# A change to a kernel

A Trainium2 kernel in Tile. Each change is traced through the code before it is run; then its result is given, and at the end why.

## The inputs

From the reference program:

~~~python
D_MODEL = 1024
BATCH = 1
SEQ = 512
DEPTH = 1
GRID_W = 64
CTX_LEN = 256
RET_HEADS = 4
RET_DK = 128
RET_DV = 128
RET_CHUNK = 128
WIN_HEADS = 8
WIN_KV_HEADS = 2
WIN_HEAD_DIM = 64
WINDOW = 128
WIN_BLOCK = 128
NA_HEADS = 8
NA_HEAD_DIM = 64
NA_ROWS_MAX = 8
NA_COLS = 16
N_EXPERTS = 16
EXPERT_HIDDEN = 1024
CAPACITY_FACTOR = 2
N_BRANCHES = 3
N_MOD = 6
ROPE_BASE = 10000.0
EPS = 1e-6
NEG_INF = -1e30
RET_QK = RET_HEADS * RET_DK
RET_V = RET_HEADS * RET_DV
WIN_Q = WIN_HEADS * WIN_HEAD_DIM
WIN_KV = WIN_KV_HEADS * WIN_HEAD_DIM
NA_W = NA_HEADS * NA_HEAD_DIM
IN_SPLITS = (('q_r', RET_QK), ('k_r', RET_QK), ('v_r', RET_V), ('g_r', RET_V),
             ('q_w', WIN_Q), ('k_w', WIN_KV), ('v_w', WIN_KV),
             ('q_n', NA_W), ('k_n', NA_W), ('v_n', NA_W),
             ('gates', N_BRANCHES * D_MODEL))
IN_COLS = 2 * RET_QK + 2 * RET_V + WIN_Q + 2 * WIN_KV + 3 * NA_W + N_BRANCHES * D_MODEL
KV_NAMES = ('k_r', 'v_r', 'k_w', 'v_w', 'k_n', 'v_n')
def setup_inputs(seed=0):
    out = dict(first_inputs(seed))
    for name, value in second_inputs(seed + 1).items():
        if name != "x":
            out[name + "_2"] = value
    return out
def setup_inputs(seed=0):
    import zlib
    import numpy as np
    out = dict(_drawn_inputs(seed))
    spreads = {}
    factors = {'b_mod': 2.985,
     'g_mix': 7.649,
     'g_ffn': 7.759,
     'ret_gn': 8.0,
     'win_sink': 8.0,
     'na_rpb': 8.0,
     'mla_q_norm_2': 8.0,
     'mla_kv_norm_2': 6.026,
     'gla_af_b_2': 5.416,
     'gla_ab_b_2': 5.725,
     'pool_scale_2': 4.481,
     'gla_af_w2_2': 3.973,
     'gla_ab_w2_2': 3.941,
     'gla_norm_2': 4.794}
    for name, (base, spread) in spreads.items():
        noise = np.random.default_rng([zlib.crc32(name.encode()), seed]).standard_normal(out[name].shape)
        drawn = base * np.exp(spread * noise) if base else spread * noise
        out[name] = jnp.asarray(drawn.astype(out[name].dtype))
    for name, factor in factors.items():
        out[name] = (out[name] * factor).astype(out[name].dtype)
    return out
~~~

## The kernel

This version passes the check below. Parts that the changes do not touch are left out, as marked.

~~~python
import itertools
import numpy as np
import concourse.bass as bass
from concourse import mybir
F32 = mybir.dt.float32
F32R = mybir.dt.float32r
U32 = mybir.dt.uint32
AF = mybir.ActivationFunctionType
ALU = mybir.AluOpType
AX = mybir.AxisListType
PSUM = bass.MemoryType.PSUM
D = 1024
# ... lines 13 to 124 left out
    at = 0
# ... lines 126 to 157 left out
def _prep2(f, o):
# ... lines 159 to 161 left out
    for l in range(2):
# ... lines 163 to 188 left out
                                       _cols(f["pool_scale_2"][l]), _cols(f["gla_norm_2"][l])], axis=1)
# ... lines 190 to 195 stand in the diff
            next(g)
        except StopIteration as e:
            return e.value
class Fill:
    def __init__(s):
        s.q, s.debt = [], 0.0
    def add(s, *gens):
        s.q += gens
    def step(s, cost):
        s.debt += cost
        while s.debt > 0 and s.q:
            try:
                s.debt -= next(s.q[0])
            except StopIteration:
                s.q.pop(0)
        if not s.q:
            s.debt = 0.0
    def flush(s):
        for g in s.q:
            drain(g)
        s.q = []
        s.debt = 0.0
def alt(main, extra, n=1, tail=True):
    for c in main:
        yield c
        for _ in range(n):
            c = next(extra, None)
            if c is not None:
                yield c
    if tail:
        yield from extra
def pace(main, extra, every):
    due = 0.0
    for c in main:
        yield c
        due += c
        while due >= every:
            due -= every
# ... lines 234 to 239 stand in the diff
            c = next(main)
        except StopIteration as e:
# ... lines 242 to 254 stand in the diff
        return s.tc.keep_in_program_order(ins)
    def uid(s, p):
        s.n += 1
        return f"{p}{s.n}"
    def tag(s, tag):
        p, tags = next(w for w in (s.where2, s.where, s.base) if tag in w[1])
        return s.tag(tags[tag]) if isinstance(tags[tag], str) else (p, tag) + tags[tag]
    def T(s, dt=F32, nm="t", tag="t", extra=0):
        p, tag, n, w = s.tag(tag)
        return p.tile([128, w], dt, name=s.uid(nm), tag=tag, bufs=n)[:, :w // 128 * 128 + extra]
    def TT(s, w, nm, tag):
        t = s.T(F32R, nm, tag)
        if s.tag(tag)[3] >= 2 * w:
            return [t[:, :w], t[:, w:2 * w]]
        return [t[:, :w], s.T(F32R, nm, tag)[:, :w]]
    def S(s, nm="s"):
        return s.sp.tile([128, 8], F32, name=s.uid(nm), tag="s8", bufs=16)
    def P1(s, tag, w=512):
        return s.pp.tile([128, w], F32, name=s.uid("ps"), tag=tag, bufs=PS[tag])
# ... lines 274 to 287 left out
        t = pool.tile(list(s.d[name].shape), F32, name=s.uid("pc"))
        s.load(t, s.d[name])
        return t
    def load(s, dst, src):
        s.nc.gpsimd.dma_start(dst, src)
    def dram(s, shape):
        return s.dp.tile(shape, F32, name=s.uid("dram"))
    def sub(s, out, a, b):
        s.nc.vector.tensor_tensor(out, a, b, ALU.subtract)
    def split(s, src, hi, lo, late=False):
        i = s.nc.scalar.copy(hi, src)
        if late:
            s.late(i)
        s.sub(lo, src, hi.bitcast(F32))
        return hi, lo
    def mm3(s, out, a, b, start, stop):
        t = s.nc.tensor
        t.matmul(out, a[0], b[0], start=start, stop=False)
        t.matmul(out, a[0], b[1], start=False, stop=False)
        t.matmul(out, a[1], b[0], start=False, stop=stop)
# ... lines 308 to 315 left out
        ps = s.mm()
# ... lines 317 to 342 left out
        ps = s.mm() if ps is None else ps
# ... lines 344 to 370 left out
        ps = s.at()
# ... lines 372 to 384 left out
    def sqrow(s, ps, x, w, k, tag="t"):
# ... lines 386 to 389 left out
    def turned(s, ps, m, n, tag="t"):
# ... lines 391 to 405 left out
    def sqadd(s, acc, x, width, tag="t", scale=1.0):
# ... lines 407 to 412 left out
    def sqsum(s, tiles, width, tag="t"):
        acc = None
        for t in tiles:
            acc = s.sqadd(acc, t, width, tag)
# ... lines 417 to 434 left out
    def gate_silu(s, ps, n, tag="pj"):
# ... lines 436 to 510 left out
        st = s.S("st")
# ... lines 512 to 556 left out
    def log_sigmoid_tiny(s, x, w):
        nc = s.nc
        A = lambda nm: s.cp.tile([128, w], F32, name=s.uid(nm))
# ... lines 560 to 583 left out
    def ret_strips(s, h):
# ... lines 585 to 587 left out
        g = s.rp.tile([128, 896], F32, name=s.uid("G"), tag="G", bufs=1)
# ... lines 589 to 591 left out
        for q in (slice(0, 512), slice(512, 896)):
            w = q.stop - q.start
            u = s.T(nm="gt")[:, :w]
            nc.vector.tensor_scalar(u, dl[:, q], s.lg[:, h:h + 1], v(0), ALU.mult, ALU.add)
            nc.vector.tensor_tensor(g[:, q], g[:, q], u, ALU.min)
        for q in (slice(0, 512), slice(512, 640)):
            u = s.T(nm="gt")[:, :q.stop - q.start]
            nc.scalar.activation(u, dl[:, q], AF.Exp, scale=v(1), bias=v(4))
            nc.vector.tensor_tensor(cg[:, q], cg[:, q], u, ALU.add)
# ... lines 601 to 606 stand in the diff
        st.update(q=q, k=k, kc=kc, gs=gs, v=v, vc=vc)
        for j in range(2):
            for n, (dst, off) in enumerate(((q, 0), (k, 2))):
# ... lines 610 to 612 left out
                dst.append(s.split(t, *s.TT(512, "qk", "pj")))
                yield 5.2
        for j in range(2):
            kt = s.T(F32R, "kc", "pj")
            ps = s.proj(win[c0 + 2 + j], s.hc, 256)
            kc.append(s.split(ps[:, :256], kt[:, :256], kt[:, 256:]))
            yield 2.6
        def put(dst, nm):
            def f(t, ps):
                if t % 2 == 0:
                    f.t = s.T(nm=nm, tag="pj")
# ... lines 624 to 628 left out
        yield from s.vproj(src, s.hx, 512, put(v, "v"))
        yield from s.vproj(src, s.hc, 256, put(vc, "vc"))
        for j in range(2):
# ... lines 632 to 637 stand in the diff
            g, cg = s.ret_strips(h)
            y = s.at()
            av = None
            for a in range(6):
# ... lines 642 to 650 left out
                A = s.T(nm="A")
# ... lines 652 to 670 left out
            nc.vector.tensor_tensor(ys, ys, st["gs"][j], ALU.mult)
# ... lines 672 to 677 stand in the diff
        ps = s.proj(win[16], s.hx)
        kf = s.T(nm="kf")
        s.rope(ps, s.wcos, s.wsin, 32, kf)
        for g in range(2):
            a, b = s.TT(512, "kw", "pj")
# ... lines 683 to 685 left out
        ps = s.proj(win[16], s.hc, 256)
        for g in range(2):
            a = s.T(F32R, "cw", "pj")
# ... lines 689 to 702 left out
    def win_q(s, i, st):
        ps = s.proj(s.d["win"][18 + i], s.hx)
        t = s.T(nm="qf")
        s.rope(ps, s.wcos, s.wsin, 32, t)
        Q = []
# ... lines 708 to 713 left out
    def pipe(s, items):
# ... lines 715 to 721 left out
            last = (rest, p)
# ... lines 723 to 728 stand in the diff
        K, C, V = st["K"][g], st["C"][g], st["V"]
        def step(qt):
            loc = [t for t in (qt - 1, qt, qt + 1) if 0 <= t < 4]
            keys = [4, 5] + loc
            n = 128 * len(keys)
            k0 = loc[0] * 128
            qs = slice(qt * 128, qt * 128 + 128)
            def score():
                pr = []
                sc2 = s.sc()
                for e in range(2):
                    hd = 2 * i + e
                    sc = sc2[:, 768 * e:768 * e + n]
                    lq = st[f"Q{i}"][e][:, qs]
                    m = 512 if e == 0 else n
                    for a, b, src, o in ((0, 256, C, 0), (256, m, K, k0), (m, n, K, k0 + 256)):
                        if a < b:
                            for j in range(2):
                                nc.tensor.matmul(sc[:, a:b], lq, src[j][:, o:o + b - a], start=j == 0, stop=j == 1)
                    for m, t in enumerate(loc):
                        o = slice(256 + 128 * m, 384 + 128 * m)
                        if t != qt:
                            nc.vector.tensor_tensor(sc[:, o], sc[:, o], s.wtri[t > qt], ALU.add)
                    pr.append(s.softmax(sc, n, 0.125, (s.nsink[:, hd:hd + 1], s.const("sink")[:, hd:hd + 1])))
                return pr
            def rest(pr):
                pts = [s.transposed(p, n) for p in pr]
                yp = s.pv(pts, [[V[t][:, 64 * g:64 * g + 64]] * 2 for t in keys])
                s.split(yp[:, 0:128], Yt[0][:, qs], Yt[1][:, qs])
            return score, rest, 1.2
# ... lines 759 to 764 stand in the diff
        for pr in range(2):
            Q, K, C, nb = [], [], [], []
            cq = c0 + 4 * pr
            ps = s.proj(win[cq], hq, out=lambda p: p.rearrange("p (b r c) -> p b r c", b=4, r=8))
            for b in range(2):
                a = s.T(F32R, "qn", "pj")
# ... lines 771 to 779 left out
            pc = s.proj(win[cq + 1], s.hc, 256)
# ... lines 781 to 785 left out
            if pr == 0:
                v, vc, VB = [], [], []
# ... lines 788 to 796 left out
                yield from s.vproj(src, s.hx, 512, put(v, "vn", "t"))
                for b in range(4):
                    t = s.T(nm="vb", tag="pj")
# ... lines 800 to 804 left out
                yield from s.vproj(src, s.hc, 256, put(vc, "vcn", "pj"))
# ... lines 806 to 811 stand in the diff
        nb = []
        for e in range(2):
            t = s.np.tile([128, 3, 256], F32, name=s.uid("nab"), tag="nab", bufs=3)
            s.load(t, s.d["nab"][4 * hf + 2 * pr + e].rearrange("v q k -> q v k"))
            nb.append(t)
        Yt = s.TT(512, "yn", "y")
        def step(b):
            def score():
                p = []
                sc2 = s.sc()
                for e in range(2):
                    sc = sc2[:, 1024 * e:1024 * e + 512]
                    lq = Q[e][:, b * 128:b * 128 + 128]
                    for n in range(2):
                        nc.tensor.matmul(sc[:, 0:256], lq, K[e][n][:, :, _NA_W0[b]:_NA_W0[b] + 32],
                                         start=n == 0, stop=n == 1)
                    for n in range(2):
                        nc.tensor.matmul(sc[:, 256:512], lq, C[e][n], start=n == 0, stop=n == 1)
                    nc.vector.tensor_tensor(sc[:, 0:256], sc[:, 0:256], nb[e][:, (0, 1, 1, 2)[b], :], ALU.add)
                    p.append(s.softmax(sc, 512, 1.0))
                return p
            def rest(p):
                pts = [s.transposed(x, 512) for x in p]
                c = [(2 * pr + e) * 64 for e in range(2)]
                vs = [[VB[b][:, i * 256 + x:i * 256 + x + 64] for x in c] for i in range(2)]
                vs += [[vc[i][:, x:x + 64] for x in c] for i in range(2)]
                yp = s.pv(pts, vs)
                hi, lo = [x.rearrange("p (r c) -> p r c", r=8)[:, :, 16 * b:16 * b + 16] for x in Yt]
                s.split(yp[:, 0:128].rearrange("p (r c) -> p r c", r=8), hi, lo)
            return score, rest, 1.1
        yield from s.pipe(step(b) for b in range(4))
# ... lines 843 to 852 left out
    def loadx(s, name, width, tag):
        tiles = []
        if width == 512:
            for k in range(8):
                t = s.T(nm="x", tag=tag)
                s.nc.sync.dma_start(t, s.d[name][:, k, :])
                tiles.append(t)
        else:
            for k in range(0, 8, 2):
                t = s.T(nm="c", tag=tag)
                s.nc.sync.dma_start(t.rearrange("p (k n) -> p k n", k=2), s.d[name][:, k:k + 2, :])
                tiles += [t[:, 0:256], t[:, 256:512]]
# ... lines 865 to 870 stand in the diff
        bm = s.const("bmod")
        x = s.loadx("xT", 512, "pj")
        rx = s.rstd_sb(s.sqsum(x, 512), D, 512)
        with s.pool("bigA") as big:
            s.nbig = 7
            drain(s.modblock(sc, s.d["wmod0"], 2048, mod, bm, 0, big))
# ... lines 877 to 882 stand in the diff
        wg = s.d["win"][34:58]
        G = lambda a, b: s.gates(wg, s.hx, 512, gd, range(a, b))
        R = [{}, {}]
        Y = []
        with s.pool("rp") as s.rp, s.pool("mr") as mr:
# ... lines 888 to 890 left out
            mods = itertools.chain(s.modblock(sc, s.d["wmod1"], 2048, mod, bm, 16, mr, bk[0]),
                                   s.modblock(sc, s.d["wmod2"], 2048, mod, bm, 32, mr, bk[1]),
                                   s.mods2(1, M[1], mr, bk[2]), s.mods2g(1, M[1], mr, bk[0]))
# ... lines 894 to 904 left out
            drain(pace(g, mods, PACE[0]))
# ... lines 906 to 911 left out
            drain(mods)
        W = {}
        YW = []
        with s.pool("wdp") as wdp:
# ... lines 916 to 920 left out
            drain(s.win_kv(W))
            drain(s.win_q(0, W))
            for i in range(4):
                if i < 3:
                    fill.q.insert(0, s.win_q(i + 1, W))
                if i == 0:
# ... lines 927 to 932 stand in the diff
            N = [{}, {}]
            YN = []
            s.ffd = s.dram([512, D])
            z = s.T(nm="z")
            nc.vector.memset(z, 0.0)
            for t in range(4):
                for g in range(2):
                    s.load(s.ffd[t * 128:t * 128 + 128, g * 512:g * 512 + 512], z)
            drain(s.na_proj(0, N[0]))
            fill.add(s.merge(1, YW, s.d["wbr"], gd, md, 512), s.na_proj(1, N[1]), G(16, 24))
            weave(s.na_attn(0, 0, N[0], YN), fill, 1.5)
            weave(s.na_attn(0, 1, N[0], YN), fill, 2.5)
            while fill.q and 0 not in N[1]:
                fill.step(5)
            weave(s.na_attn(1, 0, N[1], YN), fill, 1.5)
# ... lines 948 to 955 stand in the diff
        mods = itertools.chain(s.mods2(0, M[0], big), s.mods2g(0, M[0], big))
        drain(alt(s.merge(2, YN, s.d["wbr"], gd, md, 512, hl), mods, 1, False))
        s.A2 = s.cp.tile([128, 8], F32, name="A2")
# ... lines 959 to 964 stand in the diff
            x += [t[:, 0:512], t[:, 512:1024]]
        for k in range(8):
            s.load(x[k], s.d["xT"][:, k, :])
        acc = [None]
        def put(c, ps):
            nc.vector.scalar_tensor_tensor(x[c], ps, m2h[:, c:c + 1], x[c], ALU.mult, ALU.add)
            s.load(xd[c], x[c])
            acc[0] = s.sqadd(acc[0], x[c], 512)
        drain(alt(s.outproj(hl, s.d["wout"], 512, put), mods, 2))
        return x, s.rstd_c(acc[0], D, 512)
    def router(s, h2):
# ... lines 976 to 987 left out
        A = lambda nm, w=64: s.cp.tile([128, w], F32, name=s.uid(nm))
        v4 = lambda t: t.rearrange("p (t e) -> p t e", t=4)
        aff, st, lo = A("aff"), A("rst", 8), A("lo")
# ... lines 991 to 1004 left out
    def topk(s):
        nc, wk = s.nc, s.wk
        A = lambda nm, w=64: s.cp.tile([128, w], F32, name=s.uid(nm))
# ... lines 1008 to 1020 left out
        for e in range(2):
            r = slice(64 * e, 64 * e + 64)
# ... lines 1023 to 1026 left out
            nc.vector.tensor_copy(s.idxl[r], po[r, 30 + e:31 + e])
# ... lines 1028 to 1033 stand in the diff
        yield 3.0
# ... lines 1035 to 1040 left out
        yield from s.router(h2)
        s.h2d = s.dram([512, D])
        for t in range(4):
# ... lines 1044 to 1050 left out
                nc.scalar.dma_start(s.h2d[t * 128:t * 128 + 128, g * 512:g * 512 + 512], o)
# ... lines 1052 to 1057 stand in the diff
            if s.pre:
                s.pre -= 1
                w = s.early.tile([128, 1024], F32, name=s.uid("we"), tag="early", bufs=NEARLY)
            else:
                w = s.big.tile([128, 1024], F32, name=s.uid("we"), tag="wbig", bufs=s.nbig)
            nc.sync.dma_start(w, wx[p, i][:, h * 1024:h * 1024 + 1024])
            return w
        def group(p, c0, stat, ps, kh):
            for h in range(2):
                ws = [chunk(p, c0 + e, h) for e in range(2)]
# ... lines 1068 to 1089 left out
        for p in range(8):
# ... lines 1091 to 1106 left out
            for f in range(2):
                G = s.mm()
# ... lines 1109 to 1141 left out
    def sums(s):
        s.last, s.f = [], []
        it = s.T(nm="iota", tag="t5")
        s.load(it, s.d["iota"])
        s.place = s.T(F32R, "oh", "t5")
        s.nc.vector.tensor_scalar(s.place, it, s.idxl, None, ALU.is_equal)
        for t in range(4):
            o = s.T(nm="fo", tag="u")
# ... lines 1150 to 1155 stand in the diff
            t = s.T(nm="x", tag="fx")
            nc.sync.dma_start(t, xd[k])
# ... lines 1158 to 1163 left out
        ps = s.mm()
# ... lines 1165 to 1183 left out
    def ffn_store(s, x, r1, xd):
# ... lines 1185 to 1187 left out
        for k in range(8):
            o = s.T(nm="xo")
# ... lines 1190 to 1195 stand in the diff
        A = s.cp.tile([128, 2, 8], F32, name=f"A2{l}")
# ... lines 1197 to 1201 left out
        M.update(S=m, A=A, q=vec[:, 0:2], kv=vec[:, 2:3], ps=h[:, 0:4], gla=h[:, 4:5])
    def mods2g(s, l, M, big, ps=None):
        m = M["S"]
        yield from s.modblock(s.sc2, s.d[f"mw{l}b"], 1024, m, s.const(f"mb{l}"), 16, big, ps)
        M["G"] = G = s.cp.tile([128, 2, 8], F32, name=f"G2{l}")
        for v in range(2):
            s.nc.vector.tensor_tensor(G[:, v, :], m[:, v, 16:24], s.const(f"post{l}"), ALU.mult)
    def rmsn(s, tiles, n, dim, g, new):
        pb = s.rstd_b(s.sqsum([t[:, :n] for t in tiles], n), dim, n)
        res = []
        for k, t in enumerate(tiles):
            s.nc.vector.scalar_tensor_tensor(t[:, :n], t[:, :n], g[:, k:k + 1], pb[:, :n], ALU.mult, ALU.mult)
# ... lines 1214 to 1219 stand in the diff
        nc.scalar.copy(kv[:, :n], ps[:, :n])
        yield 5.2 * n / 512
        keep = (lambda nm: [s.kp.tile([128, 256], F32R, name=s.uid(nm), tag=nm, bufs=2) for _ in range(2)]) if n == 256 \
            else (lambda nm: s.TT(n, nm, "pj"))
        kvn = s.rmsn([kv], n, 128, M["kv"], lambda: keep("kvn"))[0]
        uk = []
        for q in range(2):
            t = s.T(nm="uk", tag="t5")
            s.load(t, s.d[f"ukv{l}"][:, q * 512:q * 512 + 512])
            uk.append(t)
        ps = s.proj(s.d[f"win{l}"][1], h, n)
        af = s.T(nm="af", tag="pj")[0:33, :n]
        nc.scalar.copy(af[0:32], ps[0:32, :n])
        nc.vector.memset(af[32:33], 1.0)
        kr = s.T(nm="krf")[:, :n]
        krs = keep("kr")
        r, r2 = slice(64, 96), slice(96, 128)
        if rope:
            t2 = s.T(nm="kr2")[:, :n]
            nc.vector.tensor_tensor(kr[r], ps[r, :n], s.const("ropem")[r, :n], ALU.mult)
            nc.vector.tensor_tensor(t2[r], ps[r2, :n], s.const("ropem")[r2, :n], ALU.mult)
            nc.vector.tensor_tensor(kr[r], kr[r], t2[r], ALU.add)
        else:
            nc.scalar.copy(kr[r], ps[r, :n])
        s.split(kr[r], krs[0][r], krs[1][r])
        yield 5.2 * n / 512
        ws = []
        for t in uk:
            ws.append(s.split(t, *s.TT(512, "ukv", "pj5"), late=LATE))
        V = []
        for t in range(n // 128):
            ps = s.mm()
            s.mm3(ps, [x[:, t * 128:t * 128 + 128] for x in kvn], ws[1], True, True)
            v = s.kp.tile([128, 512], F32, name=s.uid("vc"), tag="vc", bufs=2) if n == 256 else s.T(nm="mv", tag="pj5")
            nc.scalar.copy(v, ps)
            V.append(v)
            yield 0.7
        st.update(kvn=kvn, kr=krs, uk=ws[0], V=V, af=af)
    def mla_keys(s, hp, n, st):
        nc = s.nc
        ps = s.mm()
        s.mm3(ps[:, :n], [x[:, hp * 128:hp * 128 + 128] for x in st["uk"]], st["kvn"], True, True)
        r = slice(64, 96)
        K = []
        for e in range(2):
            kh, kl = s.TT(n, "kx", "kc" if n == 256 else "pj")
            s.split(ps[64 * e:64 * e + 64, :n], kh[0:64], kl[0:64])
            nc.scalar.copy(kh[r], st["kr"][0][r].bitcast(F32))
            nc.vector.tensor_copy(kl[r], st["kr"][1][r].bitcast(F32))
# ... lines 1269 to 1274 stand in the diff
            t = s.T(nm="qz")
            s.nc.scalar.copy(t[:, :n], ps[:, :n])
            qz.append(t)
# ... lines 1278 to 1283 stand in the diff
        nk = 128 * len(vs[0])
        f = n / 512
        X = [{} for _ in range(4)]
        def prep(hp):
            x = X[hp]
            t = s.T(nm="uq", tag="t5") if n == 256 else None
            if n == 256:
                s.load(t, s.d[f"uq{l}"][:, hp * 512:hp * 512 + 512])
            x["gs"] = s.gate_silu(s.proj(s.d[f"win{l}"][12 + hp], h, n), n)
# ... lines 1293 to 1319 left out
        def step(hp, qt):
            x = X[hp]
            qs = slice(qt * 128, qt * 128 + 128)
            def score():
                pr = []
                sc2 = s.sc()
                for e in range(2):
                    sc = sc2[:, 768 * e:768 * e + nk]
                    lq = [q[:, qs] for q in x["Q"][e]]
                    o = 512 * (1 - e) if st else 0
                    s.mm3(sc[:, o:o + 256], lq, [k[0:96] for k in x["KC"][e]], True, True)
                    if st:
                        o = 256 * e
                        s.mm3(sc[:, o:o + 512], lq, [k[0:96] for k in x["KX"][e]], True, True)
                    pr.append(s.softmax(sc, nk, 96.0 ** -0.5))
                return pr
            def rest(pr):
                if qt == 0:
                    x["ys"] = s.T(nm="ym")
                pts = [s.transposed(p, nk) for p in pr]
                yp = s.pv(pts, [[v[:, (2 * hp + e) * 64:(2 * hp + e) * 64 + 64] for e, v in enumerate(vv)]
                                for vv in zip(*vs)])
                nc.vector.scalar_tensor_tensor(x["ys"][:, qs], yp[:, 0:128], 0.5, x["gs"][:, qs], ALU.mult, ALU.mult)
                if qt == n // 128 - 1:
                    Y.append(s.split(x["ys"][:, :n], *s.TT(n, "ym", "y")))
            return score, rest
# ... lines 1346 to 1348 left out
        for hp in range(4):
            nx = prep(hp + 1) if hp < 3 else iter(())
            for qt in range(nt):
# ... lines 1352 to 1354 left out
                for _ in range(4 // nt):
                    c = next(nx, None)
# ... lines 1357 to 1363 left out
                yield c
# ... lines 1365 to 1370 stand in the diff
        for g, wd in enumerate(W_POOL):
            load = lambda pw: s.load(pw[:, 0:128], s.d[f"ukv{l}"][:, 1024 + g * 128:1152 + g * 128])
            if n == 256:
                pw = s.T(nm="pw")
                load(pw)
            ps = s.proj(win[16 + g], h, n)
            z = s.T(nm="pz", extra=16)
# ... lines 1378 to 1397 left out
            nc.vector.scalar_tensor_tensor(a, pm[:, :n], M["ps"][:, g:g + 1], gs, ALU.mult, ALU.mult)
            Y.append(s.split(a, *s.TT(n, "yp", "y")))
            yield 6.0 * n / 512
    def level_masks(s):
        if "lvm8" not in s.cache:
            m = s.cp.tile([128, 5, 32], mybir.dt.uint8, name="lvm8")
            t = s.T(nm="lvm", tag="t5")[:, :160].rearrange("p (l j) -> p l j", j=32)
            s.load(t, s.d["lvm"])
            s.nc.vector.tensor_copy(m, t)
# ... lines 1407 to 1412 stand in the diff
            s.level_masks()
        win = s.d[f"win{l}"]
        V = [s.T(nm="gv", tag="pj5") for _ in range(nch)]
        for hf in range(2):
            yield from s.vproj(win[8 + 2 * hf:10 + 2 * hf], h, n,
                               lambda t, ps: nc.scalar.copy(V[t][:, hf * 256:hf * 256 + 256], ps))
        kt, qf = [], []
        for j in range(2):
            ps = s.proj(win[4 + j], h, n)
            kt.append(s.T(nm="gk", tag="pj"))
# ... lines 1423 to 1432 left out
        for c in range(nch):
            pz = s.at()
            nc.tensor.matmul(pz, af[:, c * 128:c * 128 + 128], w33[0:33], start=True, stop=True)
            t, z = s.T(nm="la", tag="pj5"), s.T(nm="zm", tag="t5")
# ... lines 1437 to 1441 left out
            la.append(t)
# ... lines 1443 to 1448 stand in the diff
        F, B = slice(0, 64), slice(64, 128)
        ident = s.const("ident")
        v3 = lambda t: t[:, :n].rearrange("p (c j) -> p c j", j=128)
        ch = lambda c: slice(c * 128, c * 128 + 128)
        qt = {}
        if outputs:
            for b in LEVELS[2:]:
                qt[b] = s.T(nm="ql", tag="pj")
                nc.vector.memset(qt[b], 0.0)
        H = [{} for _ in range(4)]
        def pre(hd):
# ... lines 1460 to 1465 left out
            pc = s.at()
# ... lines 1467 to 1559 left out
        def states_d(hd):
# ... lines 1561 to 1563 left out
            X["vh"] = [v[:, hd * 128:hd * 128 + 128] for v in V]
            for c in range(nch):
                nc.tensor.matmul(pd[:, ch(c)], X["kk"][:, ch(c)], X["vh"][c], start=True, stop=True)
            sx = s.T(nm="st", tag="pj")
            f = s.kp.tile([128, 128], F32, name=s.uid("fin"), tag="fin", bufs=4) if s0 is None else None
            for r, order in ((F, list(range(nch))), (B, list(range(nch))[::-1])):
                for i, c in enumerate(order):
                    if i == 0:
                        if s0 is None:
                            nc.vector.memset(sx[r, ch(c)], 0.0)
                        else:
                            nc.vector.tensor_copy(sx[r, ch(c)], s0[hd][r])
                    if i + 1 < nch:
                        o = sx[r, ch(order[i + 1])]
                    elif s0 is None:
                        o = f[r]
                    else:
                        continue
                    nc.vector.scalar_tensor_tensor(o, sx[r, ch(c)], dec[r, c:c + 1], pd[r, ch(c)], ALU.mult, ALU.add)
            fin.append(f)
            X["sx"] = sx
        def query(hd):
            X = H[hd]
            qx = s.T(nm="qx")
# ... lines 1588 to 1590 left out
        def out_a(hd):
            X = H[hd]
            py = s.at()
            for c in range(nch):
                nc.tensor.matmul(py[:, ch(c)], X["sx"][:, ch(c)], X["qx"][:, ch(c)], start=True, stop=False)
                nc.tensor.matmul(py[:, ch(c)], X["vh"][c], X["acc"][:, ch(c)], start=False, stop=True)
# ... lines 1597 to 1604 left out
            nc.vector.scalar_tensor_tensor(ys[:, :n], ys[:, :n], M["gla"], pb[:, :n], ALU.mult, ALU.mult)
# ... lines 1606 to 1624 left out
        for hd in range(4):
# ... lines 1626 to 1654 left out
            yield 1.7 * k
# ... lines 1656 to 1661 stand in the diff
        def put(c, ps):
            t = s.T(nm="o", tag="pj")[:, :n]
            nc.scalar.activation(t, ps, AF.Copy, scale=0.5)
# ... lines 1665 to 1670 stand in the diff
        for c in range(8):
            x = s.T(nm="xr")[:, :n]
            s.load(x, xs(c))
            nc.vector.scalar_tensor_tensor(o[c], o[c], M["G"][:, v, c:c + 1], rb, ALU.mult, ALU.mult)
# ... lines 1675 to 1678 left out
            yield 1.2
# ... lines 1680 to 1685 stand in the diff
            if s.tag("pj")[3] == 512:
                t = s.T(nm="c", tag="pj")
                t = [t[:, 0:256], t[:, 256:512]]
            else:
                t = [s.T(nm="c", tag="pj") for _ in range(2)]
            for j in range(2):
                s.load(t[j], s.d["cT2"][:, k + j, :] if l == 0 else cd[k + j])
                acc = s.sqadd(acc, t[j], 256)
            cx += t
            yield 0.6 if l else 2.5
        rb = s.rstd_sb(acc, D, 256)
        yield 3.0
        hc = s.normmod(cx, 256, M["A"][:, 1, :], M["S"][:, 1, 0:8], lambda: s.TT(256, "hc", "hc"), rb)
        yield 3.0
        if l == 0:
            md, Y = [], []
            gates = s.d[f"win{l}"][28:52]
            yield from s.poolb(l, M, hc, 256, Y)
            yield from s.merge_g(1, Y, s.d[f"wbr{l}"], gates, hc, md, 256)
        st = {}
        yield from s.mla_kv(l, M, hc, 256, False, st)
        C.update(st, fin=[])
        G = {}
        if l:
            yield from s.gla_proj(l, M, hc, 256, st["af"], False, G)
            yield from s.gla(l, M, hc, 256, G, None, False, C["fin"], None)
            return
        qn = yield from s.mla_q(l, M, hc, 256)
        Y = []
        yield from s.mla(l, M, hc, 256, C, None, qn, False, Y)
        YG = []
        yield from s.gla_proj(l, M, hc, 256, st["af"], True, G)
        yield from s.gla(l, M, hc, 256, G, None, True, C["fin"], YG)
        yield from s.merge_g(0, Y, s.d[f"wbr{l}"], gates, hc, md, 256)
        yield from s.merge_g(2, YG, s.d[f"wbr{l}"], gates, hc, md, 256)
# ... lines 1721 to 1726 stand in the diff
            rb = s.T(nm="rb")
            nc.scalar.copy(rb, s.bcast(rr))
            a = s.cp.tile([128, 8], F32, name="Ag")
            nc.vector.tensor_tensor(a, M["A"][:, 0, :], s.const("gfin"), ALU.mult)
        else:
            rb, a = s.T(nm="rb"), M["A"][:, 0, :]
            nc.scalar.copy(rb, s.bcast(s.rstd_col(s.turned(acc, 1, 512)[0], D, 4)))
        fill.step(5.0)
        hx = s.normmod(x, 512, a, M["S"][:, 0, 0:8], lambda: s.TT(512, "hx", "hx"), rb)
        fill.step(5.0)
        if l == 0:
            s.ffn_store(x, r1, xd)
            done()
# ... lines 1740 to 1751 stand in the diff
        G = {}
        YM, YP, YG = [], [], []
        with s.pool(s.uid("mp")) as p:
            s.where2 = (p, TAGS_M)
# ... lines 1756 to 1761 stand in the diff
        with s.pool(s.uid("gp")) as p:
# ... lines 1763 to 1773 stand in the diff
    return {a: b if isinstance(b, (tuple, str)) else (b, w) for a, b in k.items()}
PACE = (2, 2.5, 2.5)
NEARLY = 20
NPRE = 44
# ... lines 1778 to 1799 stand in the diff
        k.sp = pool("sp")
# ... lines 1801 to 1803 left out
        M, C = [{}, {}], [{}, {}]
        xd, cd = k.dram([8, 128, 512]), k.dram([8, 128, 256])
# ... lines 1806 to 1810 left out
        k.kp = pool("kp")
        fill = Fill()
# ... lines 1813 to 1815 left out
        ex = k.experts()
        with k.pool("tpR") as k.early:
            k.where = (k.early, TAGS_R)
            drain(k.ffn_start(x, r))
            while k.pre:
                next(ex)
        with k.pool("tpB") as tp:
            k.where = (tp, TAGS_C)
            k.wq = tc.nc.sync
            fill.add(k.ctx2(0, M[0], cd, C[0]))
            weave(ex, fill, RATIO_E)
# ... lines 1827 to 1832 stand in the diff
        k.wq = tc.nc.sync
        with k.pool("tpX") as tp:
            k.where = (tp, TAGS_X)
            p = k.xstart(0, M[0], C[0], x, acc, xd, fill, big.close)
            f = k.xrest(0, M[0], C[0], *p, xd, None, fill)
            with k.pool("c1") as c1:
                k.where2 = (c1, TAGS_1)
                fill.add(k.ctx2(1, M[1], cd, C[1]))
                x, acc = weave(f, fill, 0.3)
                p = k.xstart(1, M[1], C[1], x, acc, xd, fill)
            k.where2 = (None, {})
            drain(k.xrest(1, M[1], C[1], *p, xd, out, fill))
def kernel(**inputs):
    import concourse.bacc as _bacc
    import concourse.tile as _tile
    from concourse.bass_utils import run_bass_kernel_spmd as _run
# ... lines 1849 to 1853 left out
    with _tile.TileContext(nc) as tc:
        body(tc, d, out)
# ... lines 1856 to 1858 stand in the diff
~~~

## The check

Each version is built for the chip and then run in the instruction-level simulator with its race detector on. The run must end, and the outputs must be finite and agree with the reference within bounds. A version can fail by a data race, a semaphore race, a deadlock, NaN or inf, wrong values, a read of memory that it has not written, or a refusal by the build. The simulator fills memory that was never written with NaN and refuses most reads of bytes that still belong to an earlier tile. Tile gives a tile its slot at its first write; tiles of one tag take their slots in the order in which the code first writes them, while other ready work may be reordered; a deadlock over slots is found when the kernel is built.

## Change 1, to the kernel above

~~~diff
--- before.py
+++ after.py
@@ -190,6 +190,7 @@
         o[f"wbr{l}"] = np.concatenate([_tiles(f[n][l]) for n in
                                        ("w_branch_mla_2", "w_branch_pool_2", "w_branch_gla_2")])
         o[f"wout{l}"] = _tiles(f["w_out_2"][l])
+MARKS = []
 def drain(g):
     while True:
         try:
@@ -234,6 +235,16 @@
             c = next(extra, None)
             if c is not None:
                 yield c
+def shared(gens, extra, n):
+    while gens:
+        for c in gens[0]:
+            yield c
+            for _ in range(n):
+                c = next(extra, None)
+                if c is not None:
+                    yield c
+        gens.pop(0)
+    yield from extra
 def weave(main, fill, ratio):
     while True:
         try:
@@ -242,13 +253,15 @@
             return e.value
         fill.step(c * ratio)
 class Kern:
-    def __init__(s, tc, ctx, d, out):
-        s.tc, s.nc, s.d, s.out, s.ctx = tc, tc.nc, d, out, ctx
+    def __init__(s, tc, ctx, d, out, dbg=None):
+        s.tc, s.nc, s.d, s.out, s.dbg, s.ctx = tc, tc.nc, d, out, dbg or {}, ctx
         s.n = 0
         s.cache = {}
         s.nflip = 0
         s.where2 = (None, {})
         s.wq = s.nc.sync
+    def mark(s, label):
+        MARKS.append((s.nc.next_id(), label))
     def pool(s, name, **k):
         return s.tc.tile_pool(name=name, bufs=1, reuse_waits="tile", **k)
     def late(s, ins):
@@ -601,6 +614,7 @@
         nc.scalar.activation(g, g, AF.Exp)
         return g, cg
     def ret_proj(s, hp, st):
+        s.mark(f"retp{hp}")
         nc = s.nc
         win, c0 = s.d["win"], 8 * hp
         q, k, kc, gs, v, vc = [], [], [], [], [], []
@@ -632,6 +646,7 @@
             gs.append(s.gate_silu(s.proj(win[c0 + 6 + j], s.hx), 512))
             yield 5.2
     def ret_attn(s, hp, st, Y):
+        s.mark(f"reta{hp}")
         nc = s.nc
         for j in range(2):
             h = 2 * hp + j
@@ -672,6 +687,7 @@
             Y.append(s.split(ys, *s.TT(512, "y", "y")))
             yield 0.9
     def win_kv(s, st):
+        s.mark("winkv")
         nc, win = s.nc, s.d["win"]
         K, C, V = [], [], []
         st.update(K=K, C=C, V=V)
@@ -723,6 +739,7 @@
         last[0](last[1])
         yield 1.5 * c
     def win_attn(s, i, st, Y):
+        s.mark("wina")
         nc = s.nc
         g = i // 2
         Yt = s.TT(512, "yw", "y")
@@ -759,6 +776,7 @@
         yield from s.pipe(step(qt) for qt in range(4))
         Y.append(Yt)
     def na_proj(s, hf, st):
+        s.mark(f"nap{hf}")
         nc, win = s.nc, s.d["win"]
         c0 = 22 + 6 * hf
         hq = [[x.rearrange("p (r b c) -> p b r c", r=8, b=4) for x in h] for h in s.hx]
@@ -806,6 +824,7 @@
                 st.update(VB=VB, vc=vc)
             st[pr] = (Q, K, C)
     def na_attn(s, hf, pr, st, Y):
+        s.mark("naa")
         nc = s.nc
         Q, K, C = st[pr]
         VB, vc = st["VB"], st["vc"]
@@ -865,6 +884,7 @@
         return tiles
     def block1_mixer(s, xd, M, ctx2):
         nc = s.nc
+        s.mark("mods1")
         sc = s.silu2("cc")
         mod = s.cp.tile([128, 2, 48], F32, name="mod1")
         s.mod = mod
@@ -877,6 +897,7 @@
         A1 = s.cp.tile([128, 2, 8], F32, name="A1")
         for v in range(2):
             nc.vector.scalar_tensor_tensor(A1[:, v, :], mod[:, v, 8:16], 1.0, s.const("gmix"), ALU.add, ALU.mult)
+        s.mark("norm1")
         s.hx = s.normmod(x, 512, A1[:, 0, :], mod[:, 0, 0:8], lambda: s.TT(512, "hx", "hx"), rx)
         md, gd = s.dram([8, 128, 512]), s.dram([24, 128, 512])
         fill = Fill()
@@ -927,6 +948,7 @@
                     fill.add(G(10, 16),
                              s.merge(0, Y, s.d["wbr"], gd, md, 512))
                 weave(s.win_attn(i, W, YW), fill, 1.5)
+            s.mark("fill")
             fill.flush()
         with s.pool("np") as s.np:
             s.where2 = (s.np, TAGS_P)
@@ -948,8 +970,10 @@
             while fill.q and 1 not in N[1]:
                 fill.step(5)
             weave(s.na_attn(1, 1, N[1], YN), fill, 1.5)
+            s.mark("fill")
             fill.flush()
         s.where2 = (None, {})
+        s.mark("mrg2")
         hl = []
         big = ctx2.enter_context(s.pool("bigA2"))
         s.nbig = 6
@@ -959,6 +983,7 @@
         nc.vector.scalar_tensor_tensor(s.A2, mod[:, 0, 32:40], 1.0, s.const("gffn"), ALU.add, ALU.mult)
         m2h = s.cp.tile([128, 8], F32, name="m2h")
         nc.vector.tensor_scalar(m2h, mod[:, 0, 16:24], 0.5, None, ALU.mult)
+        s.mark("out1")
         x = []
         for k in range(4):
             t = s.T(nm="x1", tag="u")
@@ -1028,6 +1053,7 @@
         nc.vector.tensor_copy(s.idx64[0:64], po[0:64, 16:32])
         yield 3.0
     def ffn_start(s, x, r):
+        s.mark("route")
         nc = s.nc
         rb = s.T(nm="rb", tag="t5")
         nc.scalar.copy(rb, s.bcast(r, "t5"))
@@ -1052,6 +1078,7 @@
             yield 1.0
         yield from s.topk()
     def experts(s):
+        s.mark("experts")
         nc = s.nc
         wx = s.d["wexp"]
         def chunk(p, i, h):
@@ -1150,6 +1177,7 @@
             s.load(o, s.ffd[t * 128:t * 128 + 128, :])
             s.f.append(o)
     def ffn_end(s, xd):
+        s.mark("ffnend")
         nc = s.nc
         x, f = [], s.f
         for k in range(8):
@@ -1190,6 +1218,7 @@
             nc.vector.scalar_tensor_tensor(o, x[k], s.const("gfin")[:, k:k + 1], rb, ALU.mult, ALU.mult)
             s.load(xd[k], o)
     def mods2(s, l, M, big, ps=None):
+        s.mark(f"mods2.{l}")
         nc = s.nc
         m = s.cp.tile([128, 2, 24], F32, name=f"mod2{l}")
         yield from s.modblock(s.sc2, s.d[f"mw{l}a"], 2048, m, s.const(f"mb{l}"), 0, big, ps)
@@ -1214,6 +1243,7 @@
             res.append(s.split(t[:, :n], *new()))
         return res
     def mla_kv(s, l, M, h, n, rope, st):
+        s.mark(f"kv{l}.{n}")
         nc = s.nc
         ps = s.proj(s.d[f"win{l}"][0], h, n)
         kv = s.T(nm="kvz")
@@ -1269,6 +1299,7 @@
             K.append((kh, kl))
         return K
     def mla_q(s, l, M, h, n):
+        s.mark(f"mlaq{l}.{n}")
         qz = []
         for j in range(2):
             ps = s.proj(s.d[f"win{l}"][2 + j], h, n)
@@ -1278,6 +1309,7 @@
             yield 5.2 * n / 512
         return s.rmsn(qz, n, 256, M["q"], lambda: s.TT(n, "qn", "pj"))
     def mla(s, l, M, h, n, C, st, qn, rope, Y):
+        s.mark(f"mla{l}.{n}")
         nc = s.nc
         vo = st["V"] if st else []
         vs = [vo + C["V"], C["V"] + vo]
@@ -1365,6 +1397,7 @@
         last[0](last[1])
         yield 3.0 * nk / 768
     def poolb(s, l, M, h, n, Y):
+        s.mark(f"pool{l}.{n}")
         nc = s.nc
         win = s.d[f"win{l}"]
         ed = s.const(f"pedge{n}")
@@ -1407,6 +1440,7 @@
             s.cache["lvm8"] = m
         return s.cache["lvm8"]
     def gla_proj(s, l, M, h, n, af, outputs, st):
+        s.mark(f"glap{l}.{n}")
         nc = s.nc
         nch = n // 128
         if outputs:
@@ -1443,6 +1477,7 @@
             yield 0.9
         st.update(V=V, k=kt, q=qf, la=la)
     def gla(s, l, M, h, n, st, s0, outputs, fin, Y, ytag="y"):
+        s.mark(f"gla{l}.{n}")
         nc = s.nc
         nch = n // 128
         V, la = st["V"], st["la"]
@@ -1656,6 +1691,7 @@
         out_b(3)
         yield 1.0 * k
     def finish(s, l, M, v, hl, n, xs, out, nsq):
+        s.mark(f"out{l}.{n}")
         nc = s.nc
         o = []
         acc = [None]
@@ -1665,6 +1701,7 @@
             acc[0] = s.sqadd(acc[0], t, n)
             o.append(t)
         yield from s.outproj(hl, s.d[f"wout{l}"], n, put)
+        s.mark(f"post{l}.{n}")
         rb = s.rstd_sb(acc[0], D, n)
         yield 5.0
         a = s.mm() if nsq else None
@@ -1680,6 +1717,7 @@
         return o, a
     def ctx2(s, l, M, cd, C):
         nc = s.nc
+        s.mark(f"cnorm{l}")
         cx = []
         acc = None
         for k in range(0, 8, 2):
@@ -1721,6 +1759,7 @@
         hl = [s.split(m, *s.TT(256, "mh", "hc")) for m in md]
         yield from s.finish(l, M, 1, hl, 256, lambda c: s.d["cT2"][:, c, :], lambda c: cd[c], False)
     def xstart(s, l, M, C, x, acc, xd, fill, done=None):
+        s.mark(f"norm{l}")
         nc = s.nc
         if l == 0:
             rr, r1 = acc
@@ -1740,12 +1779,12 @@
         st = {}
         gd = s.dram([24, 128, 512])
         gt = lambda a, b: s.gates(s.d[f"win{l}"][28:52], hx, 512, gd, range(a, b))
-        fill.add(gt(0, 16))
+        left = fill.q[:]
+        fill.q = [shared(left, gt(0, 16), XS)]
         weave(s.mla_kv(l, M, hx, 512, True, st), fill, XF[0])
         qn = weave(s.mla_q(l, M, hx, 512), fill, XF[1])
-        for g in fill.q[:-1]:
-            drain(g)
-        fill.q = fill.q[-1:]
+        while left:
+            fill.step(1.0)
         return hx, st, qn, gd, gt
     def xrest(s, l, M, C, hx, st, qn, gd, gt, xd, out, fill):
         md = s.dram([8, 128, 512])
@@ -1756,6 +1795,7 @@
             weave(s.mla(l, M, hx, 512, C, st, qn, True, YM), fill, XM)
         s.where2 = (None, {})
         fill.add(s.gla_proj(l, M, hx, 512, st["af"], True, G))
+        s.mark("fill")
         fill.flush()
         fill.add(s.merge(0, YM, s.d[f"wbr{l}"], gd, md, 512), s.poolb(l, M, hx, 512, YP),
                  s.merge(1, YP, s.d[f"wbr{l}"], gd, md, 512), gt(16, 24))
@@ -1763,11 +1803,17 @@
             s.where2 = (p, TAGS_G)
             weave(s.gla(l, M, hx, 512, G, C["fin"], True, [], YG), fill, 2.5)
         s.where2 = (None, {})
+        s.mark("fill")
         fill.flush()
+        s.mark("mrg")
         hl = []
         drain(s.merge(2, YG, s.d[f"wbr{l}"], gd, md, 512, hl, "hx"))
         return s.finish(l, M, 0, hl, 512, lambda c: xd[c], (lambda c: xd[c]) if out is None else lambda c: out[:, c, :],
                         out is None)
+    def dump(s, name, tiles):
+        if name in s.dbg:
+            for k, t in enumerate(tiles):
+                s.load(s.dbg[name][:, k, :], t)
 PS = {"mm": 3, "at": 2, "sc": 1}
 NRAW, NSPL = 2, 3
 def tags(w=512, **k):
@@ -1778,22 +1824,23 @@
 LATE = True
 XF = 1.0, 1.0
 XM = 0.8
+XS = 1
 TAGS_R = tags(t5=4)
 TAGS_0 = tags(1024, u=6)
 TAGS_A = tags(t=8, t5="t", y="u", pj=23, hx=16, hc=(16, 256))
 TAGS_P = tags(P=(4, 640), PT=(2, 640))
 TAGS_C = tags(256, t=(9, 272), t5=(4, 512), pj=16, kc="gl", pj5=(4, 512), y=16, hc=16, P="gh", PT="gl", md=8, gh=8, gl=6)
 TAGS_X = tags(t=(7, 528), t5="t", y="u", pj=21, pj5=8, hx=16, gh="t")
-TAGS_1 = tags(512, hc=8)
+TAGS_1 = tags(512, hc=8, pj5=4)
 TAGS_M = tags(kc=(4, 256), P=(4, 768), PT=(2, 768))
 TAGS_F = tags(fx=8, ft=3)
 RATIO_G = 2
 RATIO_E = 0.8
 TAGS_G = tags(gh=8, gl=4)
-def body(tc, d, out):
+def body(tc, d, out, dbg=None):
     from contextlib import ExitStack
     with ExitStack() as ctx:
-        k = Kern(tc, ctx, d, out)
+        k = Kern(tc, ctx, d, out, dbg)
         pool = lambda n, **kw: ctx.enter_context(tc.tile_pool(name=n, bufs=1, **kw))
         k.cp = pool("cp")
         k.wp = pool("wp")
@@ -1827,6 +1874,7 @@
             big.close()
             k.where2 = (big.enter_context(k.pool("fe", side="right")), TAGS_F)
             x, acc = weave(k.ffn_end(xd), fill, RATIO_G)
+            k.mark("fill")
             fill.flush()
             k.where2 = (None, {})
         k.where = (None, {})
@@ -1856,3 +1904,4 @@
     r = _run(nc, [arrays], core_ids=[0])
     got = r.results[0]["out_0"]
     return np.ascontiguousarray(got.transpose(2, 1, 0).reshape(1, SEQ, D))
+DUMPS = ()
~~~

### Trace

**Step 1. The hunks in order.**
- `MARKS = []`: a host list.
- `shared(gens, extra, n)`: a new generator that runs `gens[0]` and takes `n` steps of `extra` after each yield.
- `Kern.__init__`: adds `dbg`. `mark` appends `(s.nc.next_id(), label)`.
- About thirty `s.mark(...)` hunks, from `ret_proj` to `xrest` and `body`: no tile or engine instruction.
- `xstart`: `fill.add(gt(0, 16))` and the drain of `fill.q[:-1]` become `shared(left, gt(0, 16), XS)` and `while left: fill.step(1.0)`. This alters trace order on tags `t`, `pj`, `pj5`, `mm` and DRAM `gd`.
- `dump`, `DUMPS`, the `dbg` argument of `body`: no caller is printed.
- `XS = 1`.
- `TAGS_1` gains `pj5=4` in pool `c1`.

**Step 2. Do the marks emit anything?** `mark` only reads an id and appends to a list. `next_id` is not printed; it is used here as a number. `s.nc` is set in `__init__` before any mark. `dump` tests `name in s.dbg`, and `dbg or {}` is empty. These hunks touch no memory.

**Step 3. Does `shared` end, and does `while left` end?** `left = fill.q[:]` is a copy, and `shared` pops from that same list. `left` becomes empty when `gens.pop(0)` removes the last generator. After that, `yield from extra` continues the gates, and the `step` in progress ends once the debt is paid. If the gates end first, `next(extra, None)` returns None and `ctx2` continues alone. `fill.q` holds `shared` for as long as `left` is non-empty, so each `fill.step(1.0)` can advance it. The loop ends, and `ctx2` is fully traced before `xstart` returns.

**Step 4. Layer 0.** `fill.flush()` after `ffn_end` sets `s.q = []`. Lines 1827 to 1832 add nothing to `fill`. So `left = []`, and `shared` goes straight to `yield from extra`. The order is that of `fill.add(gt(0, 16))`, and layer 0 is traced as before.

**Step 5. Layer 1 order.** `fill.add(k.ctx2(1, ...))` precedes `weave(f, fill, 0.3)`.
- `finish` yields the `outproj` costs (left out), 5.0, and 8 × 1.2 = 9.6. The known part gives 0.3 × 14.6 = 4.4.
- `xstart` adds 5.0 + 5.0.
- `ctx2(1)` spends 4 × 0.6 + 3 + 3 = 8.4 before `mla_kv`.
- Its `mla_kv` at n = 256 costs 2.6 + 2.6 + 0.7 + 0.7 = 6.6, for a total of 15.0.

So `ctx2` stands in or past its `mla_kv` when `shared` begins. From there each `ctx2` yield is followed by one gate step. Before the change, `ctx2` alone consumed the debt until it ended. Now gates consume part of it, so `ctx2` lags further behind the main `mla_kv` (5.2 + 5.2 + 4 × 0.7 = 13.2) and `mla_q` (10.4), and the rest is traced in `while left`.

**Step 6. Which tiles move to `c1` under `pj5`?** `tag` looks in `where2` first, and `k.where2 = (c1, TAGS_1)` holds through `weave(f, ...)` and `xstart(1, ...)`. The lookup is global state, so every `pj5` tile traced in that block goes to `c1` with `bufs=4`. This includes the main path's tiles, not only those of `ctx2`. The requests are:
- `ctx2` `mla_kv`: `s.TT(512, "ukv", "pj5")` twice. The width is 512, below 2 × 512, so each call gives two tiles: 4 tiles.
- `ctx2` `gla_proj`: `V` gives nch = 2 tiles and `la` gives 2 tiles.
- Main `mla_kv(1, ..., 512)`: 4 `ukv` tiles, then `s.T(nm="mv", tag="pj5")` for t = 0..3: 4 tiles.

**Step 7. Do four slots serve the main `mla_kv`?** Run it as if every `ctx2` tile were already released.
- `ws[0]` hi and lo take slots 1 and 2. `ws[1]` hi and lo take slots 3 and 4.
- t = 0: `s.mm3(ps, ..., ws[1], True, True)` runs, then `nc.scalar.copy(v, ps)` is the first write of `mv` and needs a fifth slot.
- `ws[1]` is released after the t = 3 `mm3`. With `PS["mm"] = 3`, the banks for t = 0, 1, 2 are held until their copies run, so t = 3 has no bank while the t = 0 copy waits.
- `ws[0]` is kept by `st.update(... uk=ws[0], V=V)` and read in `mla_keys` as `st["uk"]`, under `mla` in `xrest`.

Even with a fourth bank, `ws[1]` would free only two slots. `uk` (2 tiles) and `V` (4 tiles) all live until `mla`, which makes 6 tiles in 4 slots.

**Step 8. Can `mla` free `uk` early enough?** `prep(hp)` lines 1293 to 1319 are left out. `mla_keys` slices `hp * 128:hp * 128 + 128` of `st["uk"]`, so `uk` is read for each head pair, through hp = 3. `nx = prep(hp + 1)` is traced inside the steps of hp, so `prep(3)` lies within hp = 2. The `pv` of hp = 0 reads all four `V` tiles through `zip(*vs)`.

Could the `prep(3)` keys run ahead? They need `pj` slots and an `mm` bank. All three `mm` banks are held by V results waiting for `mv` slots, and `mla_keys` begins with `ps = s.mm()`, first written after them in code order. The cycle is: the `mv` copy waits for a slot, the slot waits for `mla_keys` or the t = 3 `mm3`, these wait for an `mm` bank, and the bank waits for the `mv` copy. The old count confirms the demand: `TAGS_X` has `pj5=8`, exactly 4 `ukv` + 4 `mv`.

**Step 9. Does the pool's end add a fault?** `xrest(1, ...)` runs after `with k.pool("c1")` closes, and `mla` reads `st["uk"]` and `st["V"]`, which now belong to `c1`. The `mp` pool opened next may want those bytes. The builder's handling of a read after a pool closes is not printed, and the Trainium skill does not say. It could refuse while tracing, ahead of scheduling. That remains possible and unshown.

**Step 10. Space.** `c1` grows by 4 × 512 × 4 = 8192 bytes per partition, from 16384 to 24576. `c1` closes before `mp` and `gp` open, and the layer 1 `mp` holds 4 × 1024 + 4 × 3072 + 2 × 3072 = 22528 bytes at the same level. The new `c1` is 2048 bytes above that. `gp` holds 12 × 2048 = 24576 bytes, equal to the new `c1`, so the same peak is reached in `xrest` by `TAGS_G`. The full total cannot be formed, but this peak does not rise.

**Step 11. The `gd` writes.** The gates are traced earlier and write `gd[0:16]`. The `merge` reads are added after `fill.flush()` in `xrest`, which drains `shared`. Writers precede readers.

**Step 12. Weighing.** The marks, `shared` and layer 0 close. The slot cycle of steps 7 and 8 is certain on every schedule: six long-lived `pj5` tiles need four slots in `c1`. It should be found when the kernel is built. A refusal over tiles read after `c1` closes is possible but rests on unprinted behaviour, so it ranks second. The forecast is a deadlock.

Verdict before the run: it deadlocks (chance of passing: 4 in 100).

### Result

The version deadlocked.

~~~text
DeadlockException: Deadlock detected!
Tile wh3945_19783 (needed by I-19785, InstTensorCopy from kernel.py::311) is waiting for a slot of tag 'whi' of pool 'wp' (bufs=3); all of that tag's slots are held by wh3924_19663, wh3932_19705, wh3937_19739.
Tile wr3971_19901 (needed by I-19902, InstDMACopy from kernel.py::323) is waiting for a slot of tag 'wraw' of pool 'wp' (bufs=2); all of that tag's slots are held by wr3944_19781, wr3963_19857.
Tile ukv3912_19629 (needed by I-19631, InstTensorTensor from kernel.py::309) is waiting for a slot of tag 'pj5' of pool 'c1' (bufs=4); all of that tag's slots are held by gv3807_19145, gv3808_19146, la3904_19587, ukv3911_19628.
If the tiles on a line above must be live at the same time, raise bufs= for their tag or give some of them another tag.
  line 1902, in kernel: with _tile.TileContext(nc) as tc:
~~~

## Trying a fix

Steps 6 and 7 found it: the main `mla_kv` tiles `ukv3911` and `ukv3912` share `pj5` of `c1` (bufs=4) with `gv3807`, `gv3808` and `la3904` of `ctx2`. One repair is to send only `ctx2` to `c1`; the main path keeps `pj5=8` of `TAGS_X`.

~~~diff
--- before.py
+++ after.py
@@ -263,4 +263,14 @@
     def mark(s, label):
         MARKS.append((s.nc.next_id(), label))
+    def within(s, where, g):
+        while True:
+            old, s.where2 = s.where2, where
+            try:
+                c = next(g)
+            except StopIteration:
+                return
+            finally:
+                s.where2 = old
+            yield c
     def pool(s, name, **k):
         return s.tc.tile_pool(name=name, bufs=1, reuse_waits="tile", **k)
@@ -1885,6 +1895,5 @@
             f = k.xrest(0, M[0], C[0], *p, xd, None, fill)
             with k.pool("c1") as c1:
-                k.where2 = (c1, TAGS_1)
-                fill.add(k.ctx2(1, M[1], cd, C[1]))
+                fill.add(k.within((c1, TAGS_1), k.ctx2(1, M[1], cd, C[1])))
                 x, acc = weave(f, fill, 0.3)
                 p = k.xstart(1, M[1], C[1], x, acc, xd, fill)
~~~

`within` sets `where2` only while `ctx2(1)` advances. Its `pj5` tiles get four slots, the count that serves `ctx2(0)` in `TAGS_C`; the main path gets its eight in `tpX`, which outlive `c1`. Space is that of the change. The risk left is the later `ctx2` order on shared `pj` and `t`: `gla` now follows the long-lived main `kvn`, `kr`, `af` and `qn`, and its left-out lines hide its demand. A pass is more likely than not. Chance of passing: 66 in 100.

The patched version passed the check.

The pass shows that four `pj5` slots in `c1` serve `ctx2(1)` alone and that the eight of `TAGS_X` serve the main path; it was not run on a chip. The patch cures the fault for the check and keeps `shared`, `XS` and the `pj5=4` of `TAGS_1`. It gives up only the use of `c1` by the main path. The forecast pointed at the left-out lines of `gla` for its demand on `pj`; no shortage appeared.

## Why change 1 failed

The deciding rule is in the message: tiles of one tag that must be live together need that many slots. `tag` searches `s.where2` first, and `where2` is one global setting, so a table set for one woven generator also serves whichever other generator advances. Before the change `TAGS_1` had no `pj5`, and these requests fell through to `pj5=8` of `TAGS_X`.

On a chip. The build stops while the instructions are being ordered, so no program exists and nothing reaches a chip.

The trace in hindsight. Steps 6 and 7 decided it: the main `pj5` tiles land in four slots. Step 7 assumed the `ctx2` tiles released; the message shows the stall earlier, with three slots held by them. The cycle of step 8 rested in part on the left-out `prep`. Step 12 called the cycle of steps 7 and 8 certain on every schedule, which is more than the printed lines show; the build stopped on an earlier one, so the message neither confirms nor refutes the later one. Step 9 is settled only this far: no refusal preceded the deadlock. In the patched version the main `uk` and `V` no longer belong to `c1`, so that read is gone.

To carry over. When a tag is added to a tag table that `tag` searches first, list every request for that tag traced while the table is active, from the main path and the woven generators alike. Count the tiles live together against the new `bufs`.
